# A change to a kernel

A Trainium2 kernel in Tile. Each change is traced through the code before it is run; then its result is given, and at the end why.

## The inputs

From the reference program:

~~~python
D_MODEL = 1024
BATCH = 1
SEQ = 512
DEPTH = 1
HEAD_DIM = 64
D_MIX = D_MODEL
A_HEADS = D_MIX // 2 // HEAD_DIM
A_KV = A_HEADS // 4
B_HEADS = D_MIX // 2 // HEAD_DIM
B_KV = B_HEADS // 4
D_A = A_HEADS * HEAD_DIM
D_B = B_HEADS * HEAD_DIM
KV_A = A_KV * HEAD_DIM
KV_B = B_KV * HEAD_DIM
N_HEADS_TOTAL = A_HEADS + B_HEADS
SWA_WINDOW = 128
ATTN_BLOCK = 128
CMP_LEN = 32
CMP_STRIDE = 16
CMP_HIDDEN = 256
SEL_LEN = 64
SEL_TOPK = 16
NSA_WINDOW = 512
NSA_Q_CHUNK = 32
N_NSA_BRANCHES = 3
N_BUCKETS = 32
MAX_DISTANCE = 128
FORCE_BONUS = 1e4
EPS = 1e-6
PROJ_SIZES = (D_A, KV_A, KV_A, D_A,
              D_B, KV_B, KV_B, KV_B, KV_B, KV_B, KV_B, D_B, B_HEADS * N_NSA_BRANCHES)
D_PROJ = sum(PROJ_SIZES)
DEPTH_2 = 2
GRID_W = 64
CTX_LEN = 256
N_MIXERS = 4
NORM_EPS = 1e-6
ROPE_THETA = 10000.0
BLOCK = 128
NEG_INF = -1e30
DIFF_HEADS = D_MODEL // (2 * HEAD_DIM)
DIFF_V_DIM = 2 * HEAD_DIM
DIFF_QK_WIDTH = 2 * DIFF_HEADS * HEAD_DIM
DIFF_V_WIDTH = DIFF_HEADS * DIFF_V_DIM
def setup_inputs(seed=0):
    out = dict(first_inputs(seed))
    for name, value in second_inputs(seed + 1).items():
        if name != "x":
            out[name + "_2"] = value
    return out
def setup_inputs(seed=0):
    import zlib
    import numpy as np
    out = dict(_drawn_inputs(seed))
    spreads = {}
    factors = {'b_ada': 8.0,
     'norm_gain': 5.069,
     'b_nsa_gate': 8.0,
     'q_gain_a': 8.0,
     'k_gain_a': 8.0,
     'sinks': 30.008,
     'q_gain_b': 8.0,
     'k_gain_cmp': 8.0,
     'k_gain_sel': 8.0,
     'k_gain_win': 8.0,
     'cmp_pos_k': 8.0,
     'w_cmp_k1': 4.762,
     'w_cmp_k2': 4.931,
     'rel_bias': 3.548,
     'diff_q_norm_2': 8.0,
     'diff_k_norm_2': 8.0,
     'diff_lam_q1_2': 64.0,
     'diff_lam_k1_2': 64.0,
     'diff_lam_q2_2': 8.0,
     'diff_lam_k2_2': 8.0,
     'diff_subln_2': 30.443,
     'norm2_2': 8.0}
    for name, (base, spread) in spreads.items():
        noise = np.random.default_rng([zlib.crc32(name.encode()), seed]).standard_normal(out[name].shape)
        drawn = base * np.exp(spread * noise) if base else spread * noise
        out[name] = jnp.asarray(drawn.astype(out[name].dtype))
    for name, factor in factors.items():
        out[name] = (out[name] * factor).astype(out[name].dtype)
    return out
~~~

## The kernel

This version passes the check below. Parts that the changes do not touch are left out, as marked.

~~~python
import math
from contextlib import ExitStack
import numpy as np
import concourse.bass as bass
import concourse.tile as tile
import concourse.bacc as bacc
from concourse import mybir
from concourse.bass_utils import run_bass_kernel_spmd
from concourse.masks import make_identity
F32 = mybir.dt.float32
F32R = mybir.dt.float32r
AF = mybir.ActivationFunctionType
OP = mybir.AluOpType
PSUM = bass.MemoryType.PSUM
T = 512
TC = 256
D = 1024
KT = D // 128
# ... lines 19 to 21 left out
LAM0 = 0.8 - 0.6 * math.exp(0.0)
FFT = 22
NRAW = 3
def _tiles(w):
    k, n = w.shape
    return np.ascontiguousarray(
        w.reshape(k // 128, 128, n // 128, 128).transpose(2, 1, 0, 3).reshape(n // 128, 128, k))
def _ftiles(w):
    return np.ascontiguousarray(w.T.reshape(w.shape[1] // 128, 128, w.shape[0]))
def _chunks(w, n):
    k, m = w.shape
    return np.ascontiguousarray(w.reshape(8 // n, n, 128, m).transpose(0, 2, 1, 3).reshape(8 // n, 128, n * m))
def _cols(v):
    return v.reshape(-1, 128).T
def _pair_heads(w, axis):
    w = np.moveaxis(w, axis, 0)
    s = w.shape
    w = w.reshape((2, 4, 64) + s[1:]).swapaxes(0, 1).reshape(s)
    return np.moveaxis(w, 0, axis)
VEC = [
# ... lines 42 to 50 stand in the diff
    VOFF[_n] = (_o, _w)
    _o += _w
VW = _o + (_o & 1)
def _bucket(n):
    n = np.maximum(n, 0)
    nf = np.maximum(n, 1).astype(np.float32)
    large = 16 + (np.log(nf / np.float32(16)) / np.float32(math.log(8.0)) * np.float32(16)).astype(np.int32)
# ... lines 58 to 70 stand in the diff
    mask[:8, (u < 0) | (u >= 128)] = NEG
    mask[8:, u < 0] = NEG
    rows = (np.arange(T) // 64).astype(np.float32)
    cols = (np.arange(T) % 64).astype(np.float32)
    inv = (np.float32(10000.0) ** (-np.arange(16, dtype=np.float32) / np.float32(16))).astype(np.float32)
    ar = rows[None, :] * inv[:, None]
    ac = cols[None, :] * inv[:, None]
    ang = np.concatenate([ar, ar, ac, ac], 0)
# ... lines 79 to 86 stand in the diff
    g = {k: f(v) for k, v in i.items()}
    a = {}
    a["xT"] = np.ascontiguousarray(g["x"][0].T.reshape(KT, 128, T).transpose(1, 0, 2).reshape(128, KT * T))
    a["cxT"] = np.ascontiguousarray(g["ctx_2"][0].T.reshape(KT, 128, TC).transpose(1, 0, 2).reshape(128, KT * TC))
    a["c1"] = g["c"].reshape(D)
    a["c2"] = g["c_2"].reshape(D)
    a["cc"] = g["c_ctx_2"].reshape(D)
    a["wada"] = _ftiles(g["w_ada"][0])
    a["wada2"] = np.concatenate([_ftiles(g["ada_w_2"][0]), _ftiles(g["ada_w_2"][1])], 0)
    w = g["w_in"][0]
    pts = np.cumsum([512, 128, 128, 512, 512, 128, 128, 128, 128, 128, 128, 512, 24])[:-1]
    qa, ka, va, za, qb, kc, vc, ks, vs, kw, vw, zb, gb = np.split(w, pts, axis=1)
    ph = lambda m: _pair_heads(m, 1)
    a["win"] = _tiles(np.concatenate([kc, vc, ph(za), ph(zb)], 1))
    a["wqv"] = np.concatenate([ph(qa), va, vs, vw, gb], 1).reshape(8, 128, 920)
    a["wk"] = _chunks(np.concatenate([ka, ks, kw], 1), 2)
    a["wqb"] = np.concatenate([_chunks(ph(qb)[:, :256], 4), _chunks(ph(qb)[:, 256:], 4)], 0)
    wo = g["w_out"][0]
    a["wout"] = _tiles(np.concatenate([_pair_heads(wo[:512], 0), _pair_heads(wo[512:], 0)], 0))
    for n, src in (("w1k", "w_cmp_k1"), ("w1v", "w_cmp_v1")):
        m = g[src][0].reshape(4, 4, 128, 256)
        a[n] = np.ascontiguousarray(m.transpose(0, 2, 1, 3).reshape(4, 128, 1024))
    k2 = g["w_cmp_k2"][0].reshape(2, 128, 64)
    v2 = g["w_cmp_v2"][0].reshape(2, 128, 64)
    a["w2"] = np.ascontiguousarray(
# ... lines 112 to 120 stand in the diff
        m = g["ffn_w_gate_up_2"][l]
        t = _tiles(m).reshape(2, FFT, 128, 1024)
        gu.append(t.transpose(1, 0, 2, 3).reshape(2 * FFT, 128, 1024))
        d = g["ffn_w_down_2"][l]
        d = np.concatenate([d, np.zeros((24 * 128 - d.shape[0], D), d.dtype)], 0)
        dn.append(np.concatenate([_tiles(d[s * 1024:(s + 1) * 1024]) for s in range(3)], 0))
    a["gu"] = np.ascontiguousarray(np.concatenate(gu, 0))
    a["dn"] = np.ascontiguousarray(np.concatenate(dn, 0))
    a["scin"] = _tiles(g["sc_w_in_2"][0])
    a["scout"] = _tiles(g["sc_w_out_2"][0])
    two = lambda v: np.concatenate([v, v])[:, None]
    swap = lambda v: v.reshape(2, 2, 16)[:, ::-1].reshape(64)
    row = lambda v: np.broadcast_to(v.reshape(1, -1), (128, v.size))
    pos = lambda v: v.reshape(16, 128).T
    v = {
        "norm_gain": _cols(g["norm_gain"][0]), "b_ada": _cols(g["b_ada"][0]),
        "ada_b_2": _cols(g["ada_b_2"].reshape(-1)), "norm1_2": _cols(g["norm1_2"].reshape(-1)),
        "norm2_2": _cols(g["norm2_2"].reshape(-1)),
        "gqa": two(g["q_gain_a"][0]), "gka": two(g["k_gain_a"][0]), "gqb": two(g["q_gain_b"][0]),
# ... lines 140 to 152 stand in the diff
    a["vec"] = vec
    a.update(_consts())
    return {k: np.ascontiguousarray(x) for k, x in a.items()}
class Prog:
    def __init__(self, tc, aps, out, dbg=None):
        self.tc, self.nc, self.a, self.out, self.dbg = tc, tc.nc, aps, out, dbg or {}
    def v(self, name, j=0, n=None):
        o, w = VOFF[name]
        return self.vec[:, o + j:o + j + (w if n is None else n)]
    def load(self, dst, src):
        self.nc.sync.dma_start(dst, src)
    def dump(self, name, ap):
        if name in self.dbg:
            self.nc.sync.dma_start(self.dbg[name], ap)
# ... lines 167 to 177 stand in the diff
        nc = self.nc
        whi, wlo = self.weight(src, n)
        self.background(self.rate)
        res = []
        for x in xs:
            ps = self.pm.tile([128, 512], F32, name="m")
            res.append(ps)
        for x, ps in zip(xs, res):
            o = ps[:, :x[0][0].shape[-1]]
            for k in range(kt):
                st = whi[:, k * 128:(k + 1) * 128]
                nc.tensor.matmul(o, st, x[k][0], start=k == 0, stop=False)
                nc.tensor.matmul(o, st, x[k][1], start=False, stop=False)
# ... lines 191 to 201 stand in the diff
    def spread(self, r, w, heads):
        nc = self.nc
        b = self.pt.tile([128, 512], F32, name="t")
        for tt in range(w // 128):
            n = 128 // heads
            for h in range(heads):
                st = r[:, heads * tt + h:heads * tt + h + 1].to_broadcast([128, n])
                nc.tensor.matmul(b[n * h:n * h + n, tt * 128:(tt + 1) * 128], st, self.ident, start=True, stop=True)
        return b[:, :w]
    def temps(self, es, t, raw):
        self.tmp = es.enter_context(self.tc.tile_pool(name="tmp", bufs=t))
        self.nraw = raw
    def t(self):
        return self.tmp.tile([128, 512], F32, name="t", tag="t")
    def sq(self):
        return self.tmp.tile([128, 512], F32, name="sq", tag="sq", bufs=2)
    def raw(self):
        return self.tmp.tile([128, 512], F32, name="raw", tag="raw", bufs=self.nraw)
    def mod_jobs(self, wname, t0, n, cb, bias, out, alloc=None):
        def job(j):
            raw = alloc() if alloc else self.wp.tile([128, 1024], F32, name="wraw", tag="wraw", bufs=NRAW)
            self.load(raw, self.a[wname][t0 + j])
            self.nc.vector.tensor_tensor_reduce(raw, raw, cb, 1.0, bias[:, j:j + 1], OP.mult, OP.add,
                                                out[:, j:j + 1])
        return [lambda j=j: job(j) for j in range(n)]
    def background(self, n=1):
        for _ in range(min(n, len(self.bg))):
            self.bg.pop(0)()
    def norm(self, xs, A, sh, w=T):
        nc = self.nc
        ss = self.pt.tile([128, 512], F32, name="t")
        acc = self.raw()
        for k, x in enumerate(xs):
            sq = acc if k == 0 else self.sq()
            nc.scalar.activation(sq[:, :w], x, AF.Square)
            if 0 < k < KT - 1:
                nc.gpsimd.tensor_tensor(acc[:, :w], acc[:, :w], sq[:, :w], OP.add)
        n = w // 128
        for tt in range(n):
            c = slice(tt * 128, (tt + 1) * 128)
            nc.tensor.matmul(ss[:, tt:tt + 1], acc[:, c], self.ones, start=True, stop=False)
            nc.tensor.matmul(ss[:, tt:tt + 1], sq[:, c], self.ones, start=False, stop=True)
        r = self.spread(self.rsqrt(ss[:, :n], float(D), "rn"), w, 1)
        res = []
        for k, x in enumerate(xs):
            t = self.t()
            nc.vector.scalar_tensor_tensor(t[:, :w], x, A[:, k:k + 1], r, OP.mult, OP.mult)
            if w == T:
                hi = self.hn.tile([128, 512], F32R, name="hn")
                lo = self.hn.tile([128, 512], F32R, name="hn")
            else:
                hi = self.hc.tile([128, 256], F32R, name="hc")
                lo = self.hc.tile([128, 256], F32R, name="hc")
            nc.scalar.activation(hi, t[:, :w], AF.Identity, bias=sh[:, k:k + 1])
# ... lines 256 to 269 stand in the diff
        nc, tc = self.nc, self.tc
        with ExitStack() as es:
            pool = lambda n, b, **k: es.enter_context(tc.tile_pool(name=n, bufs=b, **k))
            self.cst = pool("cst", 1)
            self.wp = pool("wp", 2)
            self.hn = pool("hn", 16)
            self.hp = pool("hp", 8)
            self.stat = pool("stat", 4)
            self.dram = pool("dram", 1, space=bass.MemoryType.DRAM)
            self.setup()
            with ExitStack() as e2:
                self.block1(e2)
            with ExitStack() as e2:
                self.diff(e2)
            with ExitStack() as e2:
                self.ffn(e2, 0)
            with ExitStack() as e2:
                self.sconv(e2)
            with ExitStack() as e2:
                self.ffn(e2, 1)
    def psum(self, es, **bufs):
        for n, b in bufs.items():
            setattr(self, "p" + n, es.enter_context(self.tc.tile_pool(name="ps_" + n, bufs=b, space=PSUM)))
    def setup(self):
        nc, c = self.nc, self.cst
        self.vec = c.tile([128, VW], F32, name="vec")
        self.bc = lambda n: bass.AP(tensor=self.a[n].tensor, offset=self.a[n].offset, ap=[[0, 128], [1, D]])
        self.load(self.vec, self.a["vec"])
        self.cb2 = c.tile([128, D], F32, name="cb2")
        self.ones = c.tile([128, 1], F32, name="ones")
# ... lines 300 to 308 stand in the diff
        self.mod1 = c.tile([128, 24], F32, name="mod1")
        self.mod2 = [c.tile([128, 48], F32, name=f"mod2{l}") for l in range(2)]
        self.modc = c.tile([128, 16], F32, name="modc")
    def load_x(self):
        self.h = []
        for k in range(KT):
            t = self.hp.tile([128, T], F32, name="h", tag="h")
            self.load(t, self.a["xT"][:, k * T:(k + 1) * T])
            self.h.append(t)
    def gain(self, name, g, sc, n=8):
        t = self.cst.tile([128, 8], F32, name=name)
        self.nc.vector.scalar_tensor_tensor(t, sc, 1.0, g, OP.add, OP.mult)
        return t
    def block1(self, es):
        nc, tc, a = self.nc, self.tc, self.a
        pool = lambda n, b, **k: es.enter_context(tc.tile_pool(name=n, bufs=b, **k))
        self.psum(es, m=2, t=2, o=1, s=3)
        self.temps(es, 4, 2)
        cbp = pool("cb", 2)
        B = pool("b1", 1)
        qp = pool("qp", 8)
        kp = pool("kp", 1)
        vp = pool("vp", 1)
# ... lines 332 to 335 left out
        st = pool("st", 4)
        wide = lambda: pp.tile([128, 1280], F32, name="p")
        self.rate = 0
        ba = self.v("b_ada")
        b2 = self.v("ada_b_2")
        cb1 = cbp.tile([128, D], F32, name="cb1", tag="c")
        self.load(cb1, self.bc("c1"))
        nc.scalar.activation(cb1, cb1, AF.Silu)
        self.load_x()
        rb = B.tile([32, 16], F32, name="rb")
        self.load(rb, a["relb"])
        hot = self.wp.tile([128, 1024], F32, name="hot", tag="wraw", bufs=NRAW)
# ... lines 348 to 357 left out
            t = tp.tile([128, 512], F32, name="tt")
# ... lines 359 to 362 left out
        gk = B.tile([128, 4], F32, name="gk")
# ... lines 364 to 367 left out
        vt = []
# ... lines 369 to 375 left out
        ss = self.pt.tile([128, 512], F32, name="t")
        for k in range(KT):
            sq = self.sq()
# ... lines 379 to 387 left out
        scale, shift = ada(8), ada(0)
        qacc = [self.ps.tile([128, 512], F32, name="s") for i in range(3)] + [self.po.tile([128, 512], F32, name="o")]
        vacc = [(self.pm if i < 2 else self.pt).tile([128, 512], F32, name="m" if i < 2 else "t") for i in range(4)]
        hs = []
        for k in range(KT):
            scale[k]()
            shift[k]()
            wh, wl = self.weight(a["wqv"][k], 920)
# ... lines 396 to 406 left out
            for t in range(4):
                xh, xl = hi[:, t * 128:(t + 1) * 128], lo[:, t * 128:(t + 1) * 128]
# ... lines 409 to 423 left out
        self.rate = 2
        win = lambda j: self.lin(a["win"][j], [hs])[0]
        def head_norm(ps, w):
            n = self.t()[:, :w]
            nc.scalar.activation(n, ps, AF.Copy)
            sq = self.sq()[:, :w]
            nc.scalar.activation(sq, n, AF.Square)
            h = w // 64
            ss = st.tile([128, 8], F32, name="hss")[:, :h]
# ... lines 433 to 461 left out
        def values():
            acc = vacc
            for t in range(4):
                for b in range(3):
                    src = acc[t][:, b * 128:(b + 1) * 128].rearrange("p (g d) -> p g d", g=2)
                    dst = lambda x: x[:, t, :].rearrange("p (g d) -> p g d", g=3)[:, 0::2, :]
# ... lines 468 to 474 left out
        def gather(n, j, pos):
            ps = win(j)
            raw = self.raw()
# ... lines 478 to 488 left out
        def mlp1(n):
            x = XR[n]
            ps = self.pm.tile([128, 512], F32, name="m")
            for c in range(4):
                raw = self.wp.tile([128, 1024], F32, name="wraw", tag="wraw", bufs=NRAW)
# ... lines 494 to 502 left out
            pt = self.pt.tile([128, 512], F32, name="t")
# ... lines 504 to 511 left out
        def mlp2():
# ... lines 513 to 517 left out
            sq = self.sq()
# ... lines 519 to 521 left out
            ss = self.pt.tile([128, 512], F32, name="t")
            nc.tensor.matmul(ss[:62, :1], sq[:64, :62], self.ones[:64], start=True, stop=True)
            rk = self.rsqrt(ss[:62, :1], 64.0, "rc")
# ... lines 525 to 529 left out
            for g in range(2):
                r = slice(64 * g, 64 * g + 64)
                c = slice(32 * g, 32 * g + 31)
                src = kc[r, 31 * g:31 * g + 31]
# ... lines 534 to 549 left out
        qa, qb, kk, ot, z, ys = {}, {}, {}, {}, {}, {}
        def weights(q, kt, g, h, br):
            win_only = br == 0
            rows = slice(64 * g, 64 * g + 64)
            tt = table(h + (0 if win_only else 8), 256 if win_only else 512)
            P = []
            pw = wide()
            pc = 0
            nm = st.tile([128, 4], F32, name="nm")
            sm = st.tile([128, 4], F32, name="sm")
            for i in range(4):
                k0 = max(0, i - 1) * 128 if win_only else 0
                n = (i + 1) * 128 - k0
                o = self.ps.tile([128, 512], F32, name="s")[:, :n]
                qs = slice(i * 128, (i + 1) * 128)
                ks = slice(k0, k0 + n)
                nc.tensor.matmul(o, q[g][:, qs], kt[g][:, ks], start=True, stop=False)
                nc.tensor.matmul(o, q[g][rows, qs], kt[2][rows, ks], start=False, stop=True)
                p = pw[:, pc:pc + n]
                pc += n
                init = nsink[:, h:h + 1] if win_only else 1e30
                nc.vector.tensor_tensor_reduce(p, o, tt[:, :n][:, ::-1], -1.0, init,
                                               OP.add, OP.min, nm[:, i:i + 1])
                nc.scalar.activation(p, p, AF.Exp, bias=nm[:, i:i + 1], scale=-1.0, accum_out=sm[:, i:i + 1])
                P.append((p, n, k0 // 128))
            r = st.tile([128, 4], F32, name="rr")
            if win_only:
                es_ = st.tile([128, 4], F32, name="es")
                nc.scalar.activation(es_, nm, AF.Exp, bias=self.v("sinks", h, 1))
                nc.vector.tensor_tensor(sm, sm, es_, OP.add)
                nc.vector.reciprocal(r, sm)
            else:
                nc.vector.reciprocal(r, sm)
                nc.vector.tensor_tensor(r, r, gt[:, :, h * 3 + br], OP.mult)
            for i in range(4):
                p, n, _ = P[i]
                nc.scalar.activation(p, p, AF.Copy, scale=r[:, i:i + 1])
            return P
        def outputs(o, P, g, br):
            for gr in ([(0, 1), (2, 3)] if br == 0 else [(0,), (1,), (2, 3)]):
                ps = self.pt.tile([128, 512], F32, name="t")
                c = 0
                part = []
# ... lines 593 to 608 left out
        def cweights(j):
# ... lines 610 to 614 left out
            for g in range(2):
                ps = self.ps.tile([128, 512], F32, name="s")
                r = slice(64 * g, 64 * g + 64)
                for i in range(4):
                    qs = slice(i * 128, (i + 1) * 128)
# ... lines 620 to 637 left out
        def coutputs(o, s3):
            hi = ptp.tile([128, 512], F32R, name="pth")[:64]
            lo = ptp.tile([128, 512], F32R, name="ptl")[:64]
            pt = self.pt.tile([128, 512], F32, name="t")
# ... lines 642 to 658 left out
        def keep(x, o):
# ... lines 660 to 670 left out
        cur = {}
# ... lines 672 to 699 left out
        for c in range(4):
            wh, wl = self.weight(a["wk"][c], 768)
            self.background(self.rate)
            for x in range(2):
# ... lines 704 to 706 left out
                for t in range(4):
                    tk = slice(t * 128, (t + 1) * 128)
# ... lines 709 to 721 left out
        def qb_proj(b):
            acc = [self.pm.tile([128, 512], F32, name="m") for i in range(2)]
            for c in range(2):
                wh, wl = self.weight(a["wqb"][2 * b + c])
                self.background(self.rate)
                for x in range(4):
# ... lines 728 to 730 left out
                    for t in range(4):
                        tk = slice(t * 128, (t + 1) * 128)
# ... lines 733 to 743 left out
        q0, q1 = lambda: qb_proj(0), lambda: qb_proj(1)
        units = [
            (a_unit(0, 0), [lambda: setk(1), m1k]), (a_unit(0, 1), [lambda: setk(2), m1v]), (a_unit(1, 0), [q0]),
# ... lines 747 to 749 left out
            (b_unit(0, 1, 2), [q1]),
# ... lines 751 to 758 left out
        for (first, second), jobs in units:
# ... lines 760 to 763 left out
            for f in jobs:
# ... lines 765 to 768 left out
        self.hs1 = self.dram.tile([128, KT * T], F32, name="hs1")
        ys = [ys[x] for x in range(8)]
        for k in range(8):
            ps = self.lin(a["wout"][k], [ys])[0]
            self.resid(ps, self.mod1[:, 16 + k:17 + k], k)
            self.load(self.hs1[:, k * T:(k + 1) * T], self.h[k])
        for k in range(8):
            self.dump(f"h1_{k}", self.h[k])
        self.background(99)
    def diff(self, es):
# ... lines 779 to 785 stand in the diff
        self.bg += self.mod_jobs("wada2", 16, 32, self.cb2, self.v("ada_b_2")[:, 16:48], m[:, 16:48])
# ... lines 787 to 814 stand in the diff
            self.load(t, a["cxT"][:, i * 512:(i + 1) * 512])
# ... lines 816 to 892 stand in the diff
                e = ep.tile([128, 768], F32, name="e")
                for c in range(2):
# ... lines 895 to 906 stand in the diff
            for k2 in range(3):
                ps = self.pt.tile([128, 512], F32, name="t")
                for x in range(4):
                    kt = 2 * k2 + x // 2
                    nc.tensor.transpose(ps[:, x * 128:(x + 1) * 128], at[x % 2][:, kt * 128:(kt + 1) * 128],
                                        self.ident)
                hi = ptp.tile([128, 512], F32R, name="pth")
                lo = ptp.tile([128, 512], F32R, name="ptl")
                self.split(ps, hi, lo)
                for x in range(2):
                    kt = 2 * k2 + x
                    vh = V[p, kt][:, g * 128:(g + 1) * 128]
                    vl = V[p, kt][:, 256 + g * 128:256 + (g + 1) * 128]
                    c = slice(x * 256, (x + 1) * 256)
# ... lines 921 to 927 stand in the diff
            nc.scalar.activation(sq, orw, AF.Square)
# ... lines 929 to 947 stand in the diff
                if i == 1:
                    cur["o"] = self.po.tile([128, 512], F32, name="o")
# ... lines 950 to 984 stand in the diff
            self.load(old, self.hs1[:, kx * T:(kx + 1) * T])
            ps = self.lin(a["dwo"][kx], [[ats[x] for x in range(8)]])[0]
            t = self.hp.tile([128, T], F32, name="h", tag="h")
            nc.vector.scalar_tensor_tensor(t, ps, m[:, 16 + kx:17 + kx], old, OP.mult, OP.add)
            self.h[kx] = t
        for kx in range(8):
            self.dump(f"h2_{kx}", self.h[kx])
    def ffn(self, es, l):
        nc, tc, a = self.nc, self.tc, self.a
        pool = lambda n, b, **k: es.enter_context(tc.tile_pool(name=n, bufs=b, **k))
        m = self.mod2[l]
        self.psum(es, m=6, t=2)
        self.temps(es, 6, 2)
# ... lines 998 to 1000 left out
        A = self.gain(f"Af{l}", self.v("norm2_2")[:, 8 * l:8 * l + 8], m[:, 32:40])
        hs = self.norm(self.h, A, m[:, 24:32])
        actp = pool(f"act{l}", 32)
        sg = pool(f"sg{l}", 2)
        for s in range(3):
            n = min(8, FFT - 8 * s)
            act = []
            for j in range(n):
                t = 8 * s + j
                g = self.lin(a["gu"][44 * l + 2 * t], [hs])[0]
                u = self.lin(a["gu"][44 * l + 2 * t + 1], [hs])[0]
# ... lines 1012 to 1016 left out
                self.split(sl, hi, lo)
                act.append((hi, lo))
            for k in range(8):
                ps = self.lin(a["dn"][24 * l + 8 * s + k], [act], n, 128 * n)[0]
# ... lines 1021 to 1026 left out
    def sconv(self, es):
# ... lines 1028 to 1030 left out
        self.psum(es, m=6, t=2)
        self.temps(es, 6, 2)
        A = self.gain("As", self.v("norm1_2")[:, 8:16], m[:, 8:16])
        hs = self.norm(self.h, A, m[:, 0:8])
# ... lines 1035 to 1075 left out
~~~

## The check

Each version is built for the chip and then run in the instruction-level simulator with its race detector on. The run must end, and the outputs must be finite and agree with the reference within bounds. A version can fail by a data race, a semaphore race, a deadlock, NaN or inf, wrong values, a read of memory that it has not written, or a refusal by the build. The simulator fills memory that was never written with NaN and refuses most reads of bytes that still belong to an earlier tile. Tile gives a tile its slot at its first write; tiles of one tag take their slots in the order in which the code first writes them, while other ready work may be reordered; a deadlock over slots is found when the kernel is built.

## Change 1, to the kernel above

~~~diff
--- before.py
+++ after.py
@@ -42,9 +42,9 @@
     ("norm_gain", 8), ("b_ada", 24), ("ada_b_2", 96), ("norm1_2", 16), ("norm2_2", 16),
     ("gqa", 1), ("gka", 1), ("gqb", 1), ("gkc", 1), ("gks", 1), ("gkw", 1),
     ("sinks", 8), ("bgate", 24), ("posk", 16), ("posv", 16),
-    ("gdq", 1), ("gdk", 1), ("gdqs", 1), ("gdks", 1), ("subln", 1), ("conv", 24),
-    ("lq1", 64), ("lk1", 64), ("lq2", 64), ("lk2", 64),
+    ("gdk", 1), ("subln", 1), ("conv", 24),
 ]
+ROWS = ["gdq", "gdqs", "gdkr", "gdkrs", "lq1", "lk1", "lq2", "lk2"]
 VOFF = {}
 _o = 0
 for _n, _w in VEC:
@@ -58,13 +58,9 @@
     return np.where(n < 16, n, np.minimum(large, 31))
 def _consts():
     p = np.arange(128)
-    sel = np.zeros((128, 2), np.float32)
-    sel[:64, 0] = 1.0
-    sel[64:, 1] = 1.0
     t = np.arange(4)[None, :, None] * 128 + p[:, None, None]
     n = np.arange(32)[None, None, :]
     cmask = np.where((n < 31) & (16 * n + 31 <= t), 0.0, NEG).astype(np.float32).reshape(128, 128)
-    c128 = np.concatenate([sel, cmask], 1)
     u = np.arange(UW) - 127
     hot = (np.arange(32)[:, None] == _bucket(u)[None, :]).astype(np.float32)
     mask = np.zeros((16, UW), np.float32)
@@ -79,8 +75,9 @@
     sgn = np.where((np.arange(64) // 16) % 2 == 0, -1.0, 1.0).astype(np.float32)
     cos = np.cos(ang).astype(np.float32)
     sin = (np.sin(ang).astype(np.float32) * sgn[:, None]).astype(np.float32)
-    rope = np.concatenate([np.tile(cos, (2, 1)), np.tile(sin, (2, 1))], 1)
-    return {"c128": c128, "hot": hot, "bmask": mask,
+    tok = lambda m: m.T.reshape(4, 128, 64).transpose(1, 0, 2).reshape(128, 256)
+    rope = np.concatenate([tok(cos), tok(sin)], 1)
+    return {"cmask": cmask, "hot": hot, "bmask": mask,
             "rope": np.ascontiguousarray(rope)}
 def prep(i):
     f = lambda a: np.asarray(a)
@@ -112,9 +109,9 @@
         np.concatenate([k2, k2, v2], 2).transpose(1, 0, 2).reshape(128, 384))
     a["relb"] = g["rel_bias"]
     qkv = g["diff_w_qkv_2"][0]
-    a["dqk"] = _tiles(qkv[:, :2048])
-    wvd = qkv[:, 2048:].reshape(2, 4, 128, 4, 256)
-    a["dv"] = np.ascontiguousarray(wvd.transpose(3, 0, 2, 1, 4).reshape(8, 128, 1024))
+    part = qkv.reshape(D, 3, 2, 4, 128)
+    pair = lambda kind, p: part[:, kind, :, p].reshape(D, 256) if kind < 2 else qkv[:, 2048 + 256 * p:2304 + 256 * p]
+    a["dqkv"] = np.concatenate([_chunks(pair(kind, p), 4) for kind in range(3) for p in range(4)], 0)
     a["dwo"] = _tiles(g["diff_w_o_2"][0])
     gu, dn = [], []
     for l in range(2):
@@ -140,13 +137,17 @@
         "gkc": two(g["k_gain_cmp"][0]), "gks": two(g["k_gain_sel"][0]), "gkw": two(g["k_gain_win"][0]),
         "sinks": row(g["sinks"][0]), "bgate": row(g["b_nsa_gate"][0]),
         "posk": pos(g["cmp_pos_k"][0]), "posv": pos(g["cmp_pos_v"][0]),
-        "gdqs": two(swap(g["diff_q_norm_2"][0])), "gdks": two(swap(g["diff_k_norm_2"][0])),
-        "gdq": two(g["diff_q_norm_2"][0]), "gdk": two(g["diff_k_norm_2"][0]),
+        "gdk": two(g["diff_k_norm_2"][0]),
         "subln": g["diff_subln_2"][0][:, None],
         "conv": np.concatenate([_cols(g["sc_conv_w_2"][0][k]) for k in range(3)], 1),
+    }
+    rows = {
+        "gdq": row(g["diff_q_norm_2"][0]), "gdqs": row(swap(g["diff_q_norm_2"][0])),
+        "gdkr": row(g["diff_k_norm_2"][0]), "gdkrs": row(swap(g["diff_k_norm_2"][0])),
         "lq1": row(g["diff_lam_q1_2"][0]), "lk1": row(g["diff_lam_k1_2"][0]),
         "lq2": row(g["diff_lam_q2_2"][0]), "lk2": row(g["diff_lam_k2_2"][0]),
     }
+    a["rows"] = np.concatenate([rows[n] for n in ROWS], 1)
     vec = np.zeros((128, VW), np.float32)
     for n, (o, wd) in VOFF.items():
         vec[:, o:o + wd] = v[n]
@@ -167,11 +168,11 @@
     def split(self, src, hi, lo, eng=None):
         self.nc.scalar.activation(hi, src, AF.Copy)
         (eng or self.nc.vector).tensor_sub(lo, src, hi.bitcast(F32))
-    def weight(self, src, n=1024):
+    def weight(self, src, n=1024, pool=None):
         raw = self.wp.tile([128, 1024], F32, name="wraw", tag="wraw", bufs=NRAW)
         self.load(raw[:, :n], src[:, :n])
-        hi = self.wp.tile([128, 1024], F32R, name="whi")
-        lo = self.wp.tile([128, 1024], F32R, name="wlo")
+        hi = (pool or self.wp).tile([128, 1024], F32R, name="whi")
+        lo = (pool or self.wp).tile([128, 1024], F32R, name="wlo")
         self.split(raw[:, :n], hi[:, :n], lo[:, :n])
         return hi, lo
     def lin(self, src, xs, kt=8, n=1024, outs=None):
@@ -191,11 +192,12 @@
             for k in range(kt):
                 nc.tensor.matmul(o, wlo[:, k * 128:(k + 1) * 128], x[k][0], start=False, stop=k == kt - 1)
         return res
-    def rsqrt(self, ss, n, name):
+    def rsqrt(self, ss, n, name, r=None):
         nc = self.nc
         p, w = ss.shape
         v = self.stat.tile([128, 64], F32, name="rv", bufs=2)[:p, :w]
-        r = self.stat.tile([128, max(w, 16)], F32, name=name)[:p, :w]
+        if r is None:
+            r = self.stat.tile([128, max(w, 16)], F32, name=name)[:p, :w]
         nc.vector.tensor_scalar(v, ss, 1.0 / n, EPS, OP.mult, OP.add)
         nc.gpsimd.tensor_tensor(r, v, self.half[:p, :w], OP.pow)
         return r
@@ -256,14 +258,6 @@
             nc.vector.scalar_tensor_tensor(lo, t[:, :w], sh[:, k:k + 1], hi.bitcast(F32), OP.add, OP.subtract)
             res.append((hi, lo))
         return res
-    def head_stat(self, src, ss, c):
-        nc = self.nc
-        w = src.shape[-1]
-        sq = self.sq()
-        nc.scalar.activation(sq[:, :w], src, AF.Square)
-        for tt in range(w // 128):
-            nc.tensor.matmul(ss[:, c + 2 * tt:c + 2 * tt + 2], sq[:, tt * 128:(tt + 1) * 128], self.sel,
-                             start=True, stop=True)
     def resid(self, ps, gcol, k):
         self.nc.vector.scalar_tensor_tensor(self.h[k], ps, gcol, self.h[k], OP.mult, OP.add)
     def go(self):
@@ -300,9 +294,8 @@
         nc.vector.memset(self.ones, 1.0)
         self.half = c.tile([128, 64], F32, name="half")
         nc.vector.memset(self.half, -0.5)
-        c128 = c.tile([128, 130], F32, name="c128")
-        self.load(c128, self.a["c128"])
-        self.sel, self.cmask = c128[:, :2], c128[:, 2:130]
+        self.cmask = c.tile([128, 128], F32, name="cmask")
+        self.load(self.cmask, self.a["cmask"])
         self.ident = c.tile([128, 128], F32, name="ident")
         make_identity(nc, self.ident)
         self.bg, self.rate = [], 1
@@ -779,7 +772,7 @@
         nc, tc, a = self.nc, self.tc, self.a
         pool = lambda n, b, **k: es.enter_context(tc.tile_pool(name=n, bufs=b, **k))
         self.psum(es, m=2, t=2, o=1, s=3)
-        self.temps(es, 4, 2)
+        self.temps(es, 5, 2)
         B = pool("d1", 1)
         self.hc = pool("hc", 16)
         m, mc = self.mod2[0], self.modc
@@ -787,28 +780,37 @@
         self.rate = 1
         A = self.gain("A2", self.v("norm1_2")[:, 0:8], m[:, 8:16])
         Ac = self.gain("A2c", self.v("norm1_2")[:, 0:8], mc[:, 8:16])
-        qp = pool("dq", 6)
+        wx = pool("wx", 1)
+        qp = pool("dq", 4)
         kp = pool("dk", 8)
-        vp = pool("dv", 9)
+        vp = pool("dv", 8)
         ep = pool("de", 5)
         ptp = pool("dpt", 2)
+        up = pool("du", 2)
         st = pool("dst", 4)
-        rope_t = B.tile([128, 2 * T], F32, name="rope")
-        self.load(rope_t, a["rope"])
-        cos, sin = rope_t[:, :T], rope_t[:, T:]
-        gq = B.tile([128, 2], F32, name="dgq")
-        nc.vector.tensor_scalar(gq[:, 0:1], self.v("gdq"), 0.125, None, OP.mult)
-        nc.vector.tensor_scalar(gq[:, 1:2], self.v("gdqs"), 0.125, None, OP.mult)
+        rt, rows = self.t(), self.t()
+        self.load(rt, a["rope"])
+        self.load(rows, a["rows"])
+        row = lambda n: rows[:, 64 * ROWS.index(n):64 * ROWS.index(n) + 64]
+        tabs = []
+        for n, c in (("gdq", 0.125), ("gdkr", 1.0)):
+            for x, sw in ((0, ""), (1, "s")):
+                d = B.tile([128, 4, 64], F32, name=f"rt{n}{x}")
+                nc.vector.scalar_tensor_tensor(d, rt[:, 256 * x:256 * x + 256].rearrange("p (t d) -> p t d", d=64), c,
+                                               row(n + sw)[:, None, :].to_broadcast([128, 4, 64]),
+                                               OP.mult, OP.mult)
+                tabs.append(d)
+        gk = self.v("gdk")
         gs = B.tile([128, 1], F32, name="dgs")
         nc.vector.tensor_scalar(gs, self.v("subln"), 1.0 - LAM0, None, OP.mult)
         l4 = B.tile([128, 4], F32, name="l4")
         lj = B.tile([128, 64], F32, name="lj")
-        nc.vector.tensor_tensor_reduce(lj, self.v("lq1"), self.v("lk1"), 1.0, 0.0, OP.mult, OP.add, l4[:, 0:1])
-        nc.vector.tensor_tensor_reduce(lj, self.v("lq2"), self.v("lk2"), 1.0, 0.0, OP.mult, OP.add, l4[:, 1:2])
+        nc.vector.tensor_tensor_reduce(lj, row("lq1"), row("lk1"), 1.0, 0.0, OP.mult, OP.add, l4[:, 0:1])
+        nc.vector.tensor_tensor_reduce(lj, row("lq2"), row("lk2"), 1.0, 0.0, OP.mult, OP.add, l4[:, 1:2])
         nc.scalar.activation(l4[:, 0:2], l4[:, 0:2], AF.Exp)
-        nc.vector.tensor_tensor(l4[:, 2:3], l4[:, 0:1], l4[:, 1:2], OP.subtract)
-        lam = l4[:, 3:4]
-        nc.vector.tensor_scalar(lam, l4[:, 2:3], LAM0, None, OP.add)
+        nc.vector.tensor_tensor(l4[:, 2:3], l4[:, 1:2], l4[:, 0:1], OP.subtract)
+        nlam = l4[:, 3:4]
+        nc.vector.tensor_scalar(nlam, l4[:, 2:3], -LAM0, None, OP.add)
         cx = []
         for i in range(4):
             t = ptp.tile([128, 512], F32, name="pth" if i < 2 else "ptl")
@@ -816,77 +818,120 @@
             cx += [t[:, :TC], t[:, TC:]]
         hcx = self.norm(cx, Ac, mc[:, 0:8], TC)
         hs = self.norm(self.h, A, m[:, 0:8])
-        def rope(src, g, gs_):
-            u, s = self.t(), self.t()
-            nc.vector.scalar_tensor_tensor(u, src, g, cos, OP.mult, OP.mult)
-            nc.vector.stream_shuffle(s, src, [i ^ 16 for i in range(32)])
-            nc.vector.scalar_tensor_tensor(s, s, gs_, sin, OP.mult, OP.mult)
-            nc.gpsimd.tensor_tensor(u, u, s, OP.add)
-            return u
-        Q, K, V, RQ, ats = {}, {}, {}, {}, {}
-        def proj_q(p, mm):
-            ps = self.lin(a["dqk"][4 * mm + p], [hs])[0]
-            ss = self.pt.tile([128, 512], F32, name="t")
-            self.head_stat(ps, ss, 0)
-            RQ[p, mm] = self.rsqrt(ss[:, :8], 64.0, "rq")
-            n = rope(ps, gq[:, 0:1], gq[:, 1:2])
-            if mm == 0 and p in (1, 3):
-                hi = self.hp.tile([128, 512], F32R, name="h", tag="h")
-                lo = self.hp.tile([128, 512], F32R, name="h", tag="h")
-            else:
-                hi = qp.tile([128, 512], F32R, name="q")
-                lo = qp.tile([128, 512], F32R, name="q")
-            self.split(n, hi, lo)
-            Q[p, mm] = (hi, lo)
-        def proj_k(p, mm):
-            ps, pc = self.lin(a["dqk"][8 + 4 * mm + p], [hs, hcx])
-            ss = self.pt.tile([128, 512], F32, name="t")
-            self.head_stat(ps, ss, 0)
-            n = rope(ps, self.v("gdk"), self.v("gdks"))
-            rawc = self.raw()
-            nc.scalar.activation(rawc[:, :TC], pc[:, :TC], AF.Copy)
-            self.head_stat(rawc[:, :TC], ss, 8)
-            rt = self.rsqrt(ss[:, :12], 64.0, "rk")
-            hi = kp.tile([128, 768], F32R, name="k")
-            lo = kp.tile([128, 768], F32R, name="k")
-            nc.vector.tensor_tensor(n, n, self.spread(rt[:, :8], T, 2), OP.mult)
-            self.split(n, hi[:, :T], lo[:, :T])
-            nc.vector.scalar_tensor_tensor(rawc[:, :TC], rawc[:, :TC], self.v("gdk"),
-                                           self.spread(rt[:, 8:12], TC, 2), OP.mult, OP.mult)
-            self.split(rawc[:, :TC], hi[:, T:], lo[:, T:])
-            K[p, mm] = (hi, lo)
-        W = {}
-        def proj_v(p, t):
-            if t == 0:
-                W[p] = [self.weight(a["dv"][2 * p + c]) for c in range(2)]
-            w = W[p]
-            ps = self.pm.tile([128, 512], F32, name="m")
+        keep = self.dram.tile([128, 6 * T], F32, name="keep")
+        W, N, Q, K, V, RQ, ats = {}, {}, {}, {}, {}, {}, {}
+        def tokens(kind, p, t):
+            if (kind, p) not in W:
+                W[kind, p] = [self.weight(a["dqkv"][8 * kind + 2 * p + c], 1024, wx if c else None)
+                              for c in range(2)]
+                self.background(self.rate)
+                self.background(self.rate)
+            w = W[kind, p]
+            ps = self.pm.tile([128, 512], F32, name="m")[:, :256]
             src, t0 = (hs, t) if t < 4 else (hcx, t - 4)
             for kk in range(8):
                 c, x = divmod(kk, 4)
                 wh, wl = (w[c][i][:, x * 256:(x + 1) * 256] for i in range(2))
                 xh, xl = (src[kk][i][:, t0 * 128:(t0 + 1) * 128] for i in range(2))
-                nc.tensor.matmul(ps[:, :256], xh, wh, start=kk == 0, stop=False)
-                nc.tensor.matmul(ps[:, :256], xh, wl, start=False, stop=False)
-                nc.tensor.matmul(ps[:, :256], xl, wh, start=False, stop=kk == 7)
+                nc.tensor.matmul(ps, xh, wh, start=kk == 0, stop=False)
+                nc.tensor.matmul(ps, xh, wl, start=False, stop=False)
+                nc.tensor.matmul(ps, xl, wh, start=False, stop=kk == 7)
+            return ps
+        def stat(ps, ss):
+            sq = self.sq()[:, :256]
+            nc.scalar.activation(sq, ps, AF.Square)
+            nc.vector.tensor_reduce(ss, sq.rearrange("p (h d) -> p h d", d=64), mybir.AxisListType.X, OP.add)
+        def rope(ps, t, cos, sin, out):
+            u = up.tile([128, 256], F32, name="u")
+            v = up.tile([128, 256], F32, name="v")
+            heads = lambda x: x.rearrange("p (h d) -> p h d", d=64)
+            part = lambda x: x.rearrange("p (h a b c) -> p h a b c", a=2, b=2, c=16)
+            nc.vector.tensor_tensor(heads(u), heads(ps), cos[:, t][:, None, :].to_broadcast([128, 4, 64]), OP.mult)
+            sn = sin[:, t].rearrange("p (a b c) -> p a b c", a=2, b=2)
+            for b in range(2):
+                nc.vector.tensor_tensor(part(v)[:, :, :, b], part(ps)[:, :, :, 1 - b],
+                                        sn[:, :, b][:, None].to_broadcast([128, 4, 2, 16]), OP.mult)
+            nc.gpsimd.tensor_tensor(out, u, v, OP.add)
+        def piece(kind, p, t):
+            return N[kind, p][t // 2][:, t % 2 * 256:t % 2 * 256 + 256]
+        def proj_q(p, t):
+            if t % 2 == 0:
+                N.setdefault((0, p), []).append(self.t())
+            if t == 0:
+                RQ[p] = (st.tile([128, 16], F32, name="qss", bufs=2), st.tile([128, 16], F32, name="rq", bufs=2))
+            ps = tokens(0, p, t)
+            stat(ps, RQ[p][0][:, 4 * t:4 * t + 4])
+            rope(ps, t, tabs[0], tabs[1], piece(0, p, t))
+            if t == 3:
+                self.rsqrt(RQ[p][0], 64.0, None, RQ[p][1])
+        def turn_q(p, mm):
+            ps = self.pt.tile([128, 512], F32, name="t")
+            for t in range(4):
+                nc.tensor.transpose(ps[:, t * 128:(t + 1) * 128], piece(0, p, t)[:, mm * 128:mm * 128 + 128], self.ident)
+            al = [qp if p % 2 and (mm or x == 2) else self.hp for x in range(3)]
+            q0, q1, ql = (q.tile([128, 512], F32R, name="h" if q is self.hp else "q", tag="h" if q is self.hp else "q")
+                          for q in al)
+            for r, dst in ((slice(0, 64), q0), (slice(64, 128), q1)):
+                nc.scalar.activation(dst[0:64], ps[r], AF.Copy)
+                nc.scalar.activation(dst[64:128], ps[r], AF.Copy)
+                nc.vector.tensor_sub(ql[r], ps[r], dst[r].bitcast(F32))
+            Q[p, mm] = (q0, q1, ql)
+        def proj_k(p, t):
+            if (1, p) not in N:
+                N[1, p] = [None] * 3
+            if N[1, p][t // 2] is None:
+                N[1, p][t // 2] = self.t()
+            n = piece(1, p, t)
+            ps = tokens(1, p, t)
+            ss = st.tile([128, 4], F32, name="kss")
+            stat(ps, ss)
+            r = self.rsqrt(ss, 64.0, "rk")
+            rb = r[:, :, None].to_broadcast([128, 4, 64])
+            heads = lambda x: x.rearrange("p (h d) -> p h d", d=64)
+            if t < 4:
+                rope(ps, t, tabs[2], tabs[3], n)
+                nc.vector.tensor_tensor(heads(n), heads(n), rb, OP.mult)
+            else:
+                nc.vector.tensor_tensor(heads(n), heads(ps), rb, OP.mult)
+        def turn_k(p, mm):
+            ps = self.pt.tile([128, 512], F32, name="t")
+            for t in range(4):
+                nc.tensor.transpose(ps[:, t * 128:(t + 1) * 128], piece(1, p, t)[:, mm * 128:mm * 128 + 128], self.ident)
+            x = kp.tile([128, 768], F32R, name="k")
+            y = kp.tile([128, 768], F32R, name="k")
+            u, v = slice(0, 64), slice(64, 128)
+            nc.scalar.activation(x[u, :T], ps[u], AF.Copy)
+            nc.scalar.activation(y[v, :T], ps[v], AF.Copy)
+            nc.vector.tensor_sub(x[v, :T], ps[u], x[u, :T].bitcast(F32))
+            nc.vector.tensor_sub(y[u, :T], ps[v], y[v, :T].bitcast(F32))
+            ps = self.pt.tile([128, 512], F32, name="t")[:, :TC]
+            for t in range(2):
+                nc.tensor.transpose(ps[:, t * 128:(t + 1) * 128], piece(1, p, 4 + t)[:, mm * 128:mm * 128 + 128],
+                                    self.ident)
+            nc.scalar.activation(x[u, T:], ps[u], AF.Copy, scale=gk[u])
+            nc.scalar.activation(y[v, T:], ps[v], AF.Copy, scale=gk[v])
+            nc.vector.scalar_tensor_tensor(x[v, T:], ps[u], gk[u], x[u, T:].bitcast(F32), OP.mult, OP.subtract)
+            nc.vector.scalar_tensor_tensor(y[u, T:], ps[v], gk[v], y[v, T:].bitcast(F32), OP.mult, OP.subtract)
+            K[p, mm] = (x, y)
+        def proj_v(p, t):
+            ps = tokens(2, p, t)
             vt = vp.tile([128, 512], F32R, name="v")
-            self.split(ps[:, :256], vt[:, :256], vt[:, 256:])
+            self.split(ps, vt[:, :256], vt[:, 256:])
             V[p, t] = vt
-        def weights(p, g, i):
+        def weights(p, g, i, r0):
             rows = slice(64 * g, 64 * g + 64)
             qs = slice(i * 128, (i + 1) * 128)
             e2, sm = [], st.tile([128, 4], F32, name="sm")
             for mm in range(2):
-                q, k = Q[p, mm], K[p, mm]
+                q, k = Q[p, mm], K[p, mm][g]
                 nm = st.tile([128, 4], F32, name="nm")
-                rr = RQ[p, mm][:, 2 * i + g:2 * i + g + 1]
+                rr = RQ[p][1][:, 4 * i + 2 * mm + g:4 * i + 2 * mm + g + 1]
                 sp = []
                 for c in range(2):
                     s = self.ps.tile([128, 512], F32, name="s")[:, :384]
                     ks = slice(c * 384, (c + 1) * 384)
-                    nc.tensor.matmul(s, q[0][rows, qs], k[0][rows, ks], start=True, stop=False)
-                    nc.tensor.matmul(s, q[0][rows, qs], k[1][rows, ks], start=False, stop=False)
-                    nc.tensor.matmul(s, q[1][rows, qs], k[0][rows, ks], start=False, stop=True)
+                    nc.tensor.matmul(s, q[g][:, qs], k[:, ks], start=True, stop=False)
+                    nc.tensor.matmul(s, q[2][rows, qs], k[rows, ks], start=False, stop=True)
                     nc.vector.tensor_reduce(nm[:, c:c + 1], s, mybir.AxisListType.X, OP.max, negate=True)
                     sp.append(s)
                 nc.vector.scalar_tensor_tensor(nm[:, 2:3], nm[:, 0:1], nm[:, 1:2], rr, OP.min, OP.mult)
@@ -895,12 +940,12 @@
                     nc.scalar.activation(e[:, c * 384:(c + 1) * 384], sp[c], AF.Exp, bias=nm[:, 2:3],
                                          scale=rr, accum_out=sm[:, 2 * c + mm:2 * c + mm + 1])
                 e2.append(e)
-            r = st.tile([128, 2], F32, name="rr")
-            nc.vector.tensor_tensor(r, sm[:, 0:2], sm[:, 2:4], OP.add)
-            nc.vector.reciprocal(r, r)
-            nc.vector.tensor_tensor(r[:, 1:2], r[:, 1:2], lam, OP.mult)
-            nc.vector.tensor_scalar(e2[1], e2[1], r[:, 1:2], None, OP.mult)
-            nc.vector.scalar_tensor_tensor(e2[0], e2[0], r[:, 0:1], e2[1], OP.mult, OP.subtract)
+            d = st.tile([128, 4], F32, name="rr")
+            nc.vector.tensor_tensor(d[:, 0:2], sm[:, 0:2], sm[:, 2:4], OP.add)
+            nc.vector.reciprocal(d[:, 2:3], d[:, 1:2])
+            nc.vector.reciprocal(r0, d[:, 0:1])
+            nc.vector.scalar_tensor_tensor(d[:, 3:4], d[:, 0:1], d[:, 2:3], nlam, OP.mult, OP.mult)
+            nc.vector.scalar_tensor_tensor(e2[0], e2[1], d[:, 3:4], e2[0], OP.mult, OP.add)
             return e2[0]
         def outputs(o, at, p, g, hf):
             oh = o[:, hf * 256:(hf + 1) * 256]
@@ -921,7 +966,7 @@
                     nc.tensor.matmul(oh, vh, hi[:, c], start=kt == 0, stop=False)
                     nc.tensor.matmul(oh, vh, lo[:, c], start=False, stop=False)
                     nc.tensor.matmul(oh, vl, hi[:, c], start=False, stop=kt == 5)
-        def subln(o, x):
+        def subln(o, x, r0):
             orw = self.raw()
             nc.scalar.activation(orw, o, AF.Copy)
             sq = self.sq()
@@ -929,19 +974,30 @@
             ss = self.pt.tile([128, 512], F32, name="t")
             for tt in range(4):
                 nc.tensor.matmul(ss[:, tt:tt + 1], sq[:, tt * 128:(tt + 1) * 128], self.ones, start=True, stop=True)
-            r = self.spread(self.rsqrt(ss[:, :4], 128.0, "ro"), T, 1)
-            n = self.hp.tile([128, 512], F32, name="h", tag="h") if x < 6 else self.t()
-            nc.vector.scalar_tensor_tensor(n, orw, gs, r, OP.mult, OP.mult)
-            ats[x] = n
-        def split_o(x):
+            s2 = st.tile([128, 4], F32, name="s2")
+            nc.vector.tensor_tensor(s2, ss[:, :4], r0, OP.mult)
+            nc.vector.tensor_tensor(s2, s2, r0, OP.mult)
+            r = self.rsqrt(s2, 128.0, "ro")
+            nc.vector.tensor_tensor(r, r, r0, OP.mult)
+            nc.vector.scalar_tensor_tensor(orw, orw, gs, self.spread(r, T, 1), OP.mult, OP.mult)
+            if x < 6:
+                self.load(keep[:, x * T:(x + 1) * T], orw)
+            else:
+                split_o(x, orw)
+        def split_o(x, src=None):
+            if src is None:
+                src = self.hp.tile([128, 512], F32, name="h", tag="h")
+                self.load(src, keep[:, x * T:(x + 1) * T])
             hi = self.hn.tile([128, 512], F32R, name="hn")
             lo = self.hn.tile([128, 512], F32R, name="hn")
-            self.split(ats[x], hi, lo)
+            self.split(src, hi, lo)
             ats[x] = (hi, lo)
         cur = {}
         def unit(p, g, i):
             def first():
-                cur[i % 2] = weights(p, g, i)
+                if i == 0:
+                    cur["r0", g] = st.tile([128, 4], F32, name="r0", bufs=2)
+                cur[i % 2] = weights(p, g, i, cur["r0", g][:, i:i + 1])
                 if i % 2:
                     cur["at", i // 2] = (cur[0], cur[1])
             def second():
@@ -950,35 +1006,41 @@
                 if i % 2:
                     outputs(cur["o"], cur["at", i // 2], p, g, i // 2)
                 if i == 3:
-                    subln(cur["o"], 2 * p + g)
-                    if p == 3:
-                        for x in range(6 if g == 0 else 0):
-                            split_o(x)
-                        split_o(6 + g)
+                    subln(cur["o"], 2 * p + g, cur["r0", g])
             return first, second
         def jobs(p):
-            f = [lambda mm=mm: proj_q(p, mm) for mm in range(2)] + [lambda mm=mm: proj_k(p, mm) for mm in range(2)]
-            return f + [lambda t=t: proj_v(p, t) for t in range(6)]
-        todo = jobs(0)
-        for f in todo[:7]:
+            f = [(2.6, lambda t=t: proj_q(p, t)) for t in range(4)]
+            k = [(2.6, lambda t=t: proj_k(p, t)) for t in (4, 5, 0, 1, 2, 3)]
+            v = [(2.6, lambda t=t: proj_v(p, t)) for t in (4, 5, 0, 1, 2, 3)]
+            tq = [(0.4, lambda mm=mm: turn_q(p, mm)) for mm in range(2)]
+            tk = [(0.7, lambda mm=mm: turn_k(p, mm)) for mm in range(2)]
+            if p == 0:
+                return k[:2] + v[:2] + k[2:] + f + tk + tq, v[2:]
+            return f + k[:1] + tq + k[1:] + v[:1] + tk + v[1:2], v[2:]
+        todo, after = jobs(0)
+        for _, f in todo:
             f()
-        todo = todo[7:]
         late = None
         for p in range(4):
-            todo += jobs(p + 1)[:7] if p < 3 else []
-            after = jobs(p + 1)[7:] if p < 3 else []
-            n = len(todo)
-            done = 0
+            own = after
+            todo, after = jobs(p + 1) if p < 3 else ([], [])
+            todo = own + todo
+            total = sum(c for c, _ in todo)
+            done = 0.0
             for u in range(8):
                 first, second = unit(p, u // 4, u % 4)
                 first()
                 if late:
                     late()
                 late = second
-                while done < n and (done * 8 < n * (u + 1) or (u == 1 and done < 3)):
-                    todo.pop(0)()
-                    done += 1
-            todo = after
+                while todo and (done < total * (u + 1) / 8 - 1.0 or (u == 1 and any(x in todo for x in own))):
+                    c, f = todo.pop(0)
+                    f()
+                    done += c
+                if p == 3 and 0 < u < 7:
+                    split_o(u - 1)
+            for _, f in todo:
+                f()
         late()
         for kx in range(8):
             old = self.raw()
~~~

### Trace

1. The diff, in order.
 - `VEC`/`ROWS`: eight 64-wide or gain rows leave `vec`; a new DRAM array `rows` of 8 x 64 = 512 columns.
 - `_consts`: `sel` is dropped, `cmask` stands alone, and `rope` becomes token-major, 128 x 512.
 - `prep`: `dqk` and `dv` become `dqkv`, 24 chunks of [128, 1024].
 - `weight` gains `pool`; `rsqrt` gains `r`; `head_stat` goes; `setup` loads `cmask`.
 - `diff`: `temps` 4 to 5, new pools `wx` (1) and `du` (2), `dq` 6 to 4, `dv` 9 to 8, four rope tables, negated lambda.
 - Projections: `tokens`, `stat`, `rope`, `proj_q/k/v`, `turn_q/k` replace the old ones, with PSUM tags `m` (2) and `t` (2).
 - `weights`, `subln`, `split_o`: stacked q/k operands, deferred `r0`, DRAM tile `keep`.
 - `unit`, `jobs` and the driving loop: new order.

2. Host layouts. `tok` turns (64, 512) into (512, 64), then (4, 128, 64), then (128, 4, 64), so column 64t + d is token 128t + partition. `part = qkv.reshape(D, 3, 2, 4, 128)` sliced by `[:, kind, :, p]` gives columns mm*128 + g*64 + d, which is the old `4*mm + p` tile split. For v the slice `2048 + 256p` matches the old reshape. `_chunks(.., 4)` yields two pieces each, and the index `8*kind + 2*p + c` runs 0 to 23. These agree.

3. Tables. `row(n)` is 64 wide at `64 * ROWS.index(n)`; `rows` fills a [128, 512] tile and is loaded before the reads. The names `gdq`, `gdqs`, `gdkr`, `gdkrs` all exist. `rope` computes v[b] = ps[1-b] * sn[b], with the sign in `sin` and the swapped gain in the `s` row, as the old i^16 shuffle did. The factor 0.125 stays on q. This closes.

4. Is the stacked score right? For g = 0, q0 holds q-hi in both halves and x holds k-hi over k-lo, so `q[g][:, qs]` by `k[:, ks]` gives hi·hi + hi·lo. The second matmul on rows 0:64 adds q-lo·k-hi. For g = 1, y holds k-lo over k-hi, and rows 64:128 pick k-hi. Every half is written in `turn_k` before use. The old three products are reproduced.

5. Lambda. `l4[:, 2] = exp1 - exp0`, plus -LAM0, gives minus lambda. `d3 = s0 / s1 * (-lam)`, so e0 + e1*d3 is s0 times the wanted difference. `subln` scales the mean square by r0² and the result by r0. This is consistent.

6. Does SBUF still fit? In bytes per partition: `wp` 8192 + 8192 + 12288 = 28672; `hn` 32768; `hp` 16384; `cst` about 7136 (vec 1024, cb2 4096, the rest about 2016); `d1` 4416; `hc` 16384; `wx` 8192; `dq` 8192; `dk` 24576; `dv` 16384; `de` 15360; `dpt` 8192; `du` 4096; `tmp` (5 + 2 + 2) x 2048 = 18432; `dst` about 960. The sum is 210144. The Trainium skill's SBUF page gives about 208 KiB usable. That leaves about 2,700 for `stat`: `rv` takes 512 and each 16-wide name 256. `rn`, `rk`, `ro`, `rc` come to 1024. Names in left-out lines are not visible, so the fit is narrow but not refuted.

7. Weight slots. `tokens` does `self.weight(a["dqkv"][...], 1024, wx if c else None)`. Chunk 0 takes `whi`/`wlo` from `wp` (two slots each), and chunk 1 takes them from `wx = pool("wx", 1)`, one slot each. `W[kind, p]` caches the tiles, so later calls of the same kind read the same tiles. Question: does any other kind allocate from `wx` while an earlier kind still has calls to come?

8. For p = 0, `return k[:2] + v[:2] + k[2:] + f + tk + tq, v[2:]`, with `k` in token order (4, 5, 0, 1, 2, 3). The calls are: proj_k 4, 5; proj_v 4, 5; proj_k 0, 1, 2, 3; proj_q 0 to 3. By hand:
 - proj_k(0, 4): K chunk 0 in a `wp` slot, K chunk 1 in the only `wx` slot.
 - proj_k(0, 5): reads the same tiles.
 - proj_v(0, 4): V chunk 0 in the other `wp` slot. V chunk 1 first writes `whi` in `wx` by `self.split`, so it needs K chunk 1 released.
 - A release depends on all accessors of the tile. K chunk 1 is still read by proj_k(0, 0) to (0, 3), `wh, wl = (w[c][i]...)` with c = 1 for kk = 4..7.
 So V chunk 1 waits for those four calls.

9. Could reordering free it, with proj_k(0, 0)'s matmuls going ahead of proj_v(0, 4)'s? Each call takes `self.pm.tile([128, 512], F32, name="m")`, and `self.psum(es, m=2, ...)` gives two slots. Tag `m` is first written in code order: k4, k5, v4, v5, k0. After k4 and k5 are read out, v4 and v5 take both slots. Their first matmul (kk = 0) needs only V chunk 0, which is ready, and kk = 0..3 can run. At kk = 4 both need V chunk 1. Neither `m` tile can finish and be released, so k0's first write finds no slot.

10. The cycle is: V chunk 1 waits for K chunk 1's release; that waits for proj_k(0, 0..3); proj_k(0, 0) waits for a tag `m` slot; that waits for v4, which waits for V chunk 1. If scheduling does not move past v4 at all, the same wait stands in program order. No `wp` slot enters the cycle, and `background` only uses `wraw`, so no schedule breaks it.

11. A second instance follows: proj_q(0, 0..3) needs `wx` for Q chunk 1 while `v[2:]`, returned as `after`, runs only inside the unit loop and still reads V chunk 1. For p ≥ 1 the kinds follow one another, `v[2:]` heading the next `todo` by `own + todo`, so those trips do not interleave.

12. Remaining places. Q tiles: even p uses six of `hp`'s eight, odd p uses two plus four of `dq`. `t` tiles: two for q and three for k fill five. `keep` blocks are written by `subln` for x < 6 and read in the last group: at p = 3, u = 1..6 load x = 0..5, and x = 5's `late` runs at u = 0. No NaN or unwritten read appears.

13. Weighing. Arithmetic, layouts and operands hold, and space is tight but fits on the visible tiles. The certain fault, on every schedule, is the slot cycle between the single-slot `wx` and the two-slot tag `m` in the first jobs of p = 0. The forecast is that the build reports a deadlock over slots.

Verdict before the run: it deadlocks (chance of passing: 4 in 100).

### Result

The version deadlocked.

~~~text
DeadlockException: Deadlock detected!
Tile whi_4323 (needed by I-4325, InstActivation from kernel.py::169) is waiting for a slot of tag 'whi' (without tag= or offset=, a tile's tag is its name) of pool 'wx' (bufs=1); all of that tag's slots are held by whi_4237.
Tile whi_4556 (needed by I-4558, InstActivation from kernel.py::169) is waiting for a slot of tag 'whi' (without tag= or offset=, a tile's tag is its name) of pool 'wp' (bufs=2); all of that tag's slots are held by whi_4231, whi_4317.
Tile wraw_4566 (needed by I-4567, InstDMACopy from kernel.py::164) is waiting for a slot of tag 'wraw' (without tag= or offset=, a tile's tag is its name) of pool 'wp' (bufs=3); all of that tag's slots are held by wraw_4321, wraw_4554, wraw_4560.
Tile m_4390 (needed by I-4391, InstMatmult from kernel.py::836) is waiting for a slot of tag 'm' (without tag= or offset=, a tile's tag is its name) of pool 'ps_m' (bufs=2); all of that tag's slots are held by m_4333, m_4361.
If the tiles on a line above must be live at the same time, raise bufs= for their tag or give some of them another tag.
  line 1134, in kernel: build(nc, arrays)
  line 1129, in build: with tile.TileContext(nc) as tc:
~~~

## Trying a fix

Steps 7 to 10 found this fault. The first line is their cycle: whi_4323, V's second chunk, waits in pool wx (bufs=1) for whi_4237, K's, while m_4390 waits behind m_4333 and m_4361. Each kind's six or four calls must finish before another kind takes wx; the p = 0 list in jobs sets that order.

~~~diff
--- before.py
+++ after.py
@@ -1016,5 +1016,5 @@
             tk = [(0.7, lambda mm=mm: turn_k(p, mm)) for mm in range(2)]
             if p == 0:
-                return k[:2] + v[:2] + k[2:] + f + tk + tq, v[2:]
+                return k + f + tk + tq + v[:2], v[2:]
             return f + k[:1] + tq + k[1:] + v[:1] + tk + v[1:2], v[2:]
         todo, after = jobs(0)
~~~

K, Q and V weights now follow one another through wx, and v[2:] heads the unit loop before the next pair's Q, so step 11's trip closes too. V is complete by u = 1, before the first outputs. Tag t still peaks at 3 + 2 of 5 slots, tag v at 6 + 2 of 8. No tile is added; the narrow SBUF total of step 6 and a second fault hidden by the deadlock remain the risks. Chance of passing: 77 in 100.

The patched version passed the check.

The pass confirms that running K, then Q, then V at p = 0 removes the deadlock and uncovers no second fault in the simulator; it was not run on a chip. The patch cures the fault. It gives up V's early start among K's calls. The list for later p already keeps the kinds apart. One slip in the cause: "The first line is their cycle" fits `whi_4323`, but `m_4390` stands in the fourth of the message's `Tile` lines.

## Why change 1 failed

The rule comes from the check's text and the message: tiles of a tag are first written in code order, and a slot is reused only after release. So when a kind takes `wx` while the kind before it still has calls to come, those calls must be able to go ahead and end without a slot that the waiting kind holds. It is always safe when the kind before has no calls to come. Before the change, Q and K read their weights within one `lin` call, and only V cached its weights, with its six calls in a row.

On a chip. The build stops while the instructions are being ordered, so no program exists and nothing reaches a chip.

The trace in hindsight. The forecast was right, and by the real cause. Steps 8 to 10 decided it, and they hold. Recounted: step 6's 210144 bytes, the 24 chunks of steps 1 and 2, eight `hp` and four `dq` slots in step 12. One count in step 1 is false: seven entries leave `VEC`, not eight (`gdq`, `gdqs`, `gdks` and the four `lq`/`lk` rows), while `gdk` stays and `ROWS` lists eight names. Nothing in the verdict rests on it.

Step 11's second instance, Q's chunk 1 against the late `v[2:]`, holds in the code but no run reached it alone; the patched version does not have it, since Q comes before V there. The pass also settles for the simulator the doubts of steps 3 to 5 and 12, values and the `keep` reads, and shows that the narrow space of step 6 fits. Step 6 rested on left-out names.

To carry over. When a change caches weight tiles in a one-slot pool and reorders the jobs that read them, list each kind's first and last reader in code order. Where another kind allocates in between, check that the readers still to come can get every slot they need, PSUM slots included, while that kind waits; otherwise keep the kinds apart.
